# A change to a kernel

A Trainium2 kernel in Tile. Each change is traced through the code before it is run; then its result is given, and at the end why.

## The inputs

From the reference program:

~~~python
D_MODEL = 1024
BATCH = 1
SEQ = 512
DEPTH = 1
HEAD_DIM = 64
N_ATT_HEADS = 12
ATT_WIDTH = N_ATT_HEADS * HEAD_DIM
DILATED_PATTERNS = ((128, 1), (512, 4), (2048, 16))
ATT_BLOCK = 128
SSM_EXPAND = 2
SSM_INNER = SSM_EXPAND * D_MODEL
SSM_HEAD_DIM = 64
SSM_HEADS = SSM_INNER // SSM_HEAD_DIM
SSM_GROUPS = 8
SSM_STATE = 128
SSM_CONV = 4
SSM_CHUNK = 128
CONV_DIM = SSM_INNER + 2 * SSM_GROUPS * SSM_STATE
FFN_HIDDEN = 4 * D_MODEL
N_BRANCHES = 2
IN_SPLITS = (ATT_WIDTH, ATT_WIDTH, ATT_WIDTH, SSM_INNER, CONV_DIM, SSM_HEADS, N_BRANCHES * D_MODEL)
IN_PROJ_WIDTH = sum(IN_SPLITS)
RMS_EPS = 1e-6
D_MIX = D_MODEL
D_CONV = D_MIX // 2
D_RET = D_MIX - D_CONV
N_RET_HEADS = 4
RET_HEAD_DIM = D_RET // N_RET_HEADS
CONV_WIDTH = 31
CHUNK = 128
D_FF = ((8 * D_MODEL // 3 + 255) // 256) * 256
D_PLE = 256
ROPE_BASE = 10000.0
EPS = 1e-6
D_IN = 2 * D_CONV + 4 * D_RET
_drawn_inputs = setup_inputs
def setup_inputs(seed=0):
    out = dict(first_inputs(seed))
    for name, value in second_inputs(seed + 1).items():
        if name != "x":
            out[name + "_2"] = value
    return out
def setup_inputs(seed=0):
    import zlib
    import numpy as np
    out = dict(_drawn_inputs(seed))
    spreads = {}
    factors = {'b_gate': 8.0,
     'mix_pre_norm_2': 6.559,
     'conv_dw_b_2': 22.25,
     'conv_ln_w_2': 46.185,
     'conv_ln_b_2': 46.036,
     'mix_post_norm_2': 33.197,
     'ffn_pre_norm_2': 41.984,
     'ffn_post_norm_2': 174.815,
     'ple_post_norm_2': 200.0}
    for name, (base, spread) in spreads.items():
        noise = np.random.default_rng([zlib.crc32(name.encode()), seed]).standard_normal(out[name].shape)
        drawn = base * np.exp(spread * noise) if base else spread * noise
        out[name] = __import__('jax').numpy.asarray(drawn.astype(out[name].dtype))
    for name, factor in factors.items():
        out[name] = (out[name] * factor).astype(out[name].dtype)
    return out
~~~

## The kernel

This version passes the check below. Parts that the changes do not touch are left out, as marked.

~~~python
from contextlib import ExitStack
from types import SimpleNamespace
import concourse.bass as bass
import concourse.tile as tile
from concourse import mybir
from concourse._compat import with_exitstack
F32 = mybir.dt.float32
F32R = mybir.dt.float32r
AF = mybir.ActivationFunctionType
ALU = mybir.AluOpType
PSUM = bass.MemoryType.PSUM
P = 128
S = 512
D = 1024
NT = S // P
KD = D // P
EPS = 1e-6
Q0, K0, V0, Z0 = 0, 768, 1536, 2304
XBC0, B0, C0, DT0, G0 = 4352, 6400, 7424, 8448, 8480
N_HEADS = 12
GROUPS = 8
RET_SCALE = 128.0 ** -0.5
CONV2 = 31
D_FF2 = 2816
def alibi():
    def pow2(m):
        start = 2.0 ** (-8.0 / m)
        return [start ** (i + 1) for i in range(m)]
    return pow2(8) + pow2(16)[0::2][:4]
# ... lines 30 to 47 left out
    half = 64
# ... lines 49 to 59 left out
RET_CD = [(1.0 - 2.0 ** (-5.0 - h)) ** 128 for h in range(4)]
# ... lines 61 to 69 left out
):
    nc = tc.nc
    act, dve, pool, pe, dma = nc.scalar, nc.vector, nc.gpsimd, nc.tensor, nc.sync
    const = ctx.enter_context(tc.tile_pool(name="const", bufs=1))
    wp = ctx.enter_context(tc.tile_pool(name="wp", bufs=1))
    wrp = ctx.enter_context(tc.tile_pool(name="wrp", bufs=2))
    wsp = ctx.enter_context(tc.tile_pool(name="wsp", bufs=6))
    nbp = ctx.enter_context(tc.tile_pool(name="nbp", bufs=2))
    smp = ctx.enter_context(tc.tile_pool(name="smp", bufs=4))
    psp = ctx.enter_context(tc.tile_pool(name="psp", bufs=8, space=PSUM))
    def ps_tile(name):
        return psp.tile([P, 512], F32, tag="ps", name=name)
    def dump(name, ap):
        if dbg is not None and name in dbg:
            nc.sync.dma_start(dbg[name], ap)
    N = SimpleNamespace(extra=None, slots=0, pools=0)
    state = SimpleNamespace(clock=0.0, inside=False)
    L_SSD = (4.0, 7.0, 8.0, 7.0)
    L_ATT = (3.0, 5.0, 1.5, 3.0)
    tasks = []
    def cost(us):
        state.clock += us
    def run_stage(t):
        state.inside = True
        try:
            lat = next(t.gen)
            t.ready = state.clock + lat if lat >= 0 else t.ready - lat
        except StopIteration:
            t.done = True
            tasks.remove(t)
        state.inside = False
    def poll():
        if state.inside:
            return
        for t in list(tasks):
            while not t.done and t.ready <= state.clock and (t.after is None or t.after.done):
                run_stage(t)
    def side(gen, delay=0.0, after=None):
        t = SimpleNamespace(gen=gen, ready=state.clock + delay, done=False, after=after)
        tasks.append(t)
        return t
    def require(*ts):
        for t in ts:
            while not t.done:
                live = [q for q in tasks if q.after is None or q.after.done]
                nxt = min(live, key=lambda q: q.ready)
                state.clock = max(state.clock, nxt.ready)
                run_stage(nxt)
    def free_size(ap):
        n = 1
        for d in ap.shape[1:]:
            n *= d
        return n
    def mm(o, lhsT, rhs, start, stop):
        n, m = free_size(o), free_size(lhsT)
        if lhsT.dtype == F32R:
            cost(max(n, 256) / 2400.0)
        else:
            cost(max(4 * n, 256) / 2400.0 * (0.55 if m <= 64 else 1.0))
        pe.matmul(o, lhsT=lhsT, rhs=rhs, start=start, stop=stop)
    def tr(o, i, idn):
        cost(0.109)
        pe.transpose(o, i, idn)
    c0_sb = const.tile([P, 3 * P + 32 + P + 16], F32, name="c0_sb")
    dma.dma_start(c0_sb[:, 0:P], c0[:, 0:P])
    ident = c0_sb[:, 0:P]
    triu = c0_sb[:, P:2 * P]
    ones = c0_sb[:, 2 * P:3 * P]
    sel = const.tile([64, 32], F32R, name="sel")
    ones_r = const.tile([P, P], F32R, name="ones_r")
# ... lines 140 to 142 left out
    neghalf = const.tile([P, 1], F32, name="neghalf")
    dve.memset(neghalf, -0.5)
    eps_c = const.tile([P, 1], F32, name="eps_c")
    dve.memset(eps_c, EPS)
    def bcast_rows(v, n):
        return bass.AP(v.tensor, v.offset, [[0, P], [1, n]])
    def norm_vec(v, name):
        t = nbp.tile([P, D], F32, tag="nb", name=name)
        dma.dma_start(t, bcast_rows(v, D))
        return t
    def slot(name):
        N.slots += 1
        if N.extra is not None and N.slots % 8 >= 6:
            return N.extra.tile([P, 2, 1024], F32R, tag="wx", name=name)
        return wsp.tile([P, 2, 1024], F32R, tag="ws", name=name)
    lo_eng = {"e": dve}
    def split_weights(dst_hi, dst_lo, src):
        act.copy(dst_hi, src)
        lo_eng["e"].tensor_sub(dst_lo, src, dst_hi)
    def lo_on_pool(load):
        def f():
            lo_eng["e"] = pool
            r = load()
            lo_eng["e"] = dve
            return r
        return f
    def load_fm(pieces, nk, name):
        raw = wrp.tile([P, 2048], F32, tag="wr", name=f"{name}r")
# ... lines 171 to 176 left out
        slots = []
# ... lines 178 to 183 left out
    def load_tm(pieces, nk, per, name):
        raw = wrp.tile([P, 2048], F32, tag="wr", name=f"{name}r")
        width = sum(n for _, n in pieces)
        rv = raw[:, :nk * width].rearrange("p (k c) -> p k c", k=nk)
        c = 0
        for src, n in pieces:
            dma.dma_start(rv[:, :, c:c + n], src.rearrange("(k p) c -> p k c", p=P))
            c += n
        res = []
        for k in range(0, nk, per):
            m = min(per, nk - k)
            s = slot(f"{name}s{k}")
            v = s[:, :, :m * width].rearrange("p h (k c) -> p h k c", k=m)
            split_weights(v[:, 0], v[:, 1], rv[:, k:k + m, :])
            for j in range(m):
                res.append((v[:, 0, j, :], v[:, 1, j, :]))
        return res
    def fm_mm(ps, w, xf, ks, first=True, last=True, n0=0, n1=S):
        n = len(ks)
        for i, (kw, kx) in enumerate(ks):
            hi, lo = xf(kx, 0)[:, n0:n1], xf(kx, 1)[:, n0:n1]
            mm(ps[:, n0:n1], lhsT=w[:, 0, kw, :], rhs=hi, start=first and i == 0, stop=False)
            mm(ps[:, n0:n1], lhsT=w[:, 0, kw, :], rhs=lo, start=False, stop=False)
            mm(ps[:, n0:n1], lhsT=w[:, 1, kw, :], rhs=hi, start=False, stop=last and i == n - 1)
            poll()
    def tm_mm(ps, ws, xf, t, kx0=0, first=True, last=True):
        n = len(ws)
        for i, (hi, lo) in enumerate(ws):
            xh = xf(kx0 + i, 0)[:, t * P:(t + 1) * P]
            xl = xf(kx0 + i, 1)[:, t * P:(t + 1) * P]
            mm(ps, lhsT=xh, rhs=hi, start=first and i == 0, stop=False)
            mm(ps, lhsT=xh, rhs=lo, start=False, stop=False)
            mm(ps, lhsT=xl, rhs=hi, start=False, stop=last and i == n - 1)
            poll()
    def split_fm(dst, src):
        act.copy(dst[:, 0], src)
        dve.tensor_sub(dst[:, 1], src, dst[:, 0])
    units = []
    def unit(load, compute):
        units.append((load, compute))
    def step(fn):
        units.append((None, lambda _: fn()))
    AHEAD = 2
# ... lines 227 to 242 left out
    def rstd_of(parts, name):
        v = smp.tile([P, 1], F32, tag="ms", name=f"{name}v")
        if len(parts) == 2:
            dve.tensor_scalar(v, parts[0], parts[1], EPS, op0=ALU.add, op1=ALU.add)
        else:
            dve.tensor_scalar(v, parts[0], 1.0, EPS, op0=ALU.mult, op1=ALU.add)
        r = smp.tile([P, 1], F32, tag="rstd", name=f"{name}r")
        pool.tensor_tensor(r, v, neghalf, op=ALU.pow)
        return r
    def square_sum(src, junk, name):
        ss = smp.tile([P, 1], F32, tag="ss", name=f"{name}ss", bufs=8)
        act.activation(junk, src, AF.Square, scale=1.0 / 32.0, accum_out=ss)
        return ss
    def to_fm(src, u, t, name):
        for hf in range(2):
            ps = ps_tile(f"{name}{hf}")
            pv = ps.rearrange("p (k c) -> p k c", k=4)
            for k in range(4):
                tr(pv[:, k, :], src[:, (hf * 4 + k) * P:(hf * 4 + k + 1) * P], ident)
            sl = slice(hf * 4, hf * 4 + 4)
            act.copy(u[:, 0, sl, t * P:(t + 1) * P], pv)
            dve.tensor_sub(u[:, 1, sl, t * P:(t + 1) * P], pv, u[:, 0, sl, t * P:(t + 1) * P])
    def u_acc(u):
        return lambda k, hl: u[:, hl, k, :]
    up = ctx.enter_context(tc.tile_pool(name="up", bufs=1))
    spill = ctx.enter_context(tc.tile_pool(name="spill", bufs=1, space=bass.MemoryType.DRAM))
    wi = w_in[0]
    KK8 = [(k, k) for k in range(8)]
    held = {}
    def next_u(name):
        return up.tile([P, 2, KD, S], F32R, tag="U", name=name)
    def pools(stack, *specs):
        for name, bufs, *rest in specs:
            kw = {"side": rest[0]} if rest else {}
            N.pools += 1
            setattr(N, name, stack.enter_context(tc.tile_pool(name=f"{name}_{N.pools}", bufs=bufs, **kw)))
    def ld(w, c, n, r0=0, nk=8, name=""):
        return lambda: load_fm([(w[r0:r0 + nk * P, c:c + n], n)], nk, name)
    def ld2(a, b, name):
        return lambda: load_fm([a, b], 8, name)
    x_v = x[0].rearrange("(t p) d -> t p d", p=P)
    U = next_u("U1")
    XU = u_acc(U)
    u_ready = {}
    def norm_into(src, tmp, wb, u, t, name):
        ss = square_sum(src, tmp, name)
        r = rstd_of([ss], name)
        dve.scalar_tensor_tensor(tmp, src, r[:, 0:1], wb, op0=ALU.mult, op1=ALU.mult)
        yield 3.0
        to_fm(tmp, u, t, name)
    convT = const.tile([P, P], F32, name="convT")
    vecT = const.tile([P, 76], F32, name="vecT")
    dwT = const.tile([P, 124], F32, name="dwT")
    dskip = const.tile([P, 16], F32, name="dskip")
    dtb = const.tile([P, 32], F32, name="dtb")
    ea = const.tile([P, 32], F32, name="ea")
    vlds = ExitStack()
    vld = vlds.enter_context(tc.tile_pool(name="vld", bufs=1, side="right"))
    sv = SimpleNamespace()
    def load_vectors():
        dma.dma_start(c0_sb[:, P:], c0[:, P:])
        r0 = vld.tile([P, P], F32, name="r0")
        dma.dma_start(r0, conv_w[0].rearrange("t (b p) -> (t b) p", p=P))
        r1 = vld.tile([76, P], F32, name="r1")
# ... lines 307 to 311 left out
        r2 = vld.tile([124, P], F32, name="r2")
        dma.dma_start(r2, conv_dw_w_2[0].rearrange("t (b p) -> (t b) p", p=P))
        dcol = vld.tile([32, 1], F32, name="dcol")
# ... lines 315 to 317 left out
        sv.r0, sv.r1, sv.r2, sv.dcol = r0, r1, r2, dcol
    def small_vectors():
        r0, r1, r2, dcol = sv.r0, sv.r1, sv.r2, sv.dcol
# ... lines 321 to 325 left out
        dm = vld.tile([32, 16], F32, name="dm")
# ... lines 327 to 336 left out
    x0p = x0s.enter_context(tc.tile_pool(name="x0", bufs=4, side="right"))
    wb0 = nbp.tile([P, D], F32, tag="nb", name="wb_mix")
    xts = [x0p.tile([P, D], F32, tag="xt", name=f"x0_{t}") for t in range(NT)]
    dma.dma_start(xts[0], x_v[0])
    dma.dma_start(wb0, bcast_rows(norm_mix_pre_w, D))
    def first_norm(t):
        xn = x0p.tile([P, D], F32, tag="xn", name=f"xn_{t}", bufs=2)
        u_ready["U1", t] = side(norm_into(xts[t], xn, wb0, U, t, f"n0_{t}"))
    ph1 = ExitStack()
    dtp = ph1.enter_context(tc.tile_pool(name="dtp", bufs=1))
    acs = dtp.tile([P, NT, 32], F32, name="acs")
    dt_sb = dtp.tile([P, NT, 32], F32, name="dt_sb")
    wd = dtp.tile([P, NT, 32], F32, name="wd")
    etot = dtp.tile([P, NT, 32], F32, name="etot")
    A2 = dtp.tile([64, S], F32R, name="A2")
    att_dram = [spill.tile([P, S], F32, name=f"attd{m}") for m in range(KD)]
    gs_dram = [spill.tile([P, S], F32, name=f"gsd{m}") for m in range(KD)]
    att = ExitStack()
    ap_ = att.enter_context(tc.tile_pool(name="ap", bufs=1))
    qkp = att.enter_context(tc.tile_pool(name="qkp", bufs=2))
    scp = att.enter_context(tc.tile_pool(name="scp", bufs=2))
    c1_sb = ap_.tile([P, 2 * 896], F32, name="c1_sb")
    vT = ap_.tile([P, NT, 768], F32, name="vT")
    dtraw = ap_.tile([P, NT, 32], F32, name="dtraw")
    def dt_math():
        n = [P, NT, 32]
        def tmp(name):
            return ap_.tile(n, F32, name=name)
# ... lines 365 to 376 left out
        la = ap_.tile([P, NT, 2, 32], F32, name="la")
# ... lines 378 to 381 left out
        ps = ps_tile("dtps")
        pv = ps[:, 0:128].rearrange("p (c h) -> p c h", c=NT)
        pt = ps[:, 128:256].rearrange("p (c h) -> p c h", c=NT)
# ... lines 385 to 394 left out
        ah = ap_.tile([64, S], F32R, name="ah")
# ... lines 396 to 411 left out
    def v_compute1(ws):
        for t in range(NT):
            ps = ps_tile(f"v1_{t}")
            tm_mm(ps[:, 0:288], ws, XU, t)
            act.copy(vT[:, t, 512:768], ps[:, 0:256])
            dve.tensor_copy(dtraw[:, t, :], ps[:, 256:288])
        held["dt"] = side(dt_math())
    def load_v0():
        r = load_tm([(wi[0:512, V0:V0 + 512], 512)], 4, 2, "wv0")
        dma.dma_start(xts[1], x_v[1])
        r += load_tm([(wi[512:1024, V0:V0 + 512], 512)], 4, 2, "wv1")
        dma.dma_start(xts[2], x_v[2])
        dma.dma_start(xts[3], x_v[3])
        load_vectors()
        dma.dma_start(c1_sb, c1)
        return r
    def load_v1():
        r = []
        for j, (k0, nk) in enumerate(((0, 3), (3, 3), (6, 2))):
            rows = wi[k0 * P:(k0 + nk) * P]
            r += load_tm([(rows[:, V0 + 512:V0 + 768], 256), (rows[:, DT0:DT0 + 32], 32)], nk, nk, f"wv2{j}")
        return r
    unit(load_v0, v_compute0)
    unit(load_v1, v_compute1)
    AO = []
    slopes = alibi()
    OFF = [0, 128, 384, 768]
    def attention(qs, kk, kl, pr):
        ps_of = {}
        scs = []
        for e in range(2):
            h = 2 * pr + e
            G = scp.tile([P, 896], F32, tag="G", name=f"G{h}", bufs=1)
            dve.scalar_tensor_tensor(G, c1_sb[:, 0:896], -slopes[h], c1_sb[:, 896:1792], op0=ALU.mult, op1=ALU.add)
            sc = scp.tile([P, 1280], F32, tag=f"sc{e}", name=f"sc{h}", bufs=1)
            scs.append(sc)
            mx = smp.tile([P, NT], F32, tag="mx", name=f"mx{h}")
            ls = smp.tile([P, NT], F32, tag="ls", name=f"ls{h}")
# ... lines 450 to 473 left out
        for e in range(2):
# ... lines 475 to 478 left out
            PT = scp.tile([P, 1280], F32, tag=f"PT{e}", name=f"PT{h}", bufs=1)
# ... lines 480 to 495 left out
        ao = N.aop.tile([P, 2, S], F32R, tag="ao", name=f"ao{pr}")
        split_fm(ao, po)
        AO.append(ao)
    def qk_compute(pr):
        def f(ws):
            qs = [qkp.tile([P, S], F32R, tag=f"qs{e}", name=f"qs{pr}_{e}") for e in range(2)]
            kk = [qkp.tile([P, S], F32R, tag=f"kk{e}", name=f"kk{pr}_{e}") for e in range(2)]
            kl = qkp.tile([P, S], F32R, tag="kl", name=f"kl{pr}")
# ... lines 504 to 517 left out
    for pr in range(6):
        unit(ld2((wi[:, Q0 + pr * P:Q0 + (pr + 1) * P], P), (wi[:, K0 + pr * P:K0 + (pr + 1) * P], P), f"wqk{pr}"),
             qk_compute(pr))
    gt = {}
    def gate_compute(kind, i):
        def f(ws):
            for m in range(2):
# ... lines 525 to 527 left out
                if kind == 0:
                    t = N.gap.tile([P, S], F32, name=f"gt{blk}")
                else:
                    t = N.gp.tile([P, S], F32, tag="cv", name=f"gt{blk}")
# ... lines 532 to 534 left out
                else:
                    dma.dma_start(gs_dram[2 * i + m], t)
        return f
    def att_proj(i):
        def f(ws):
            require(*[held["att", pr] for pr in range(6)])
            for m in range(2):
                ps = ps_tile(f"ap{i}_{m}")
                fm_mm(ps, ws[m], lambda k, hl: AO[k][:, hl, :], [(k, k) for k in range(6)])
                t = gt[2 * i + m]
                dve.tensor_mul(t, ps, t)
                dma.dma_start(att_dram[2 * i + m], t)
        return f
    for i in range(4):
        unit(ld(wi, G0 + 256 * i, 256, name=f"wga{i}"), gate_compute(0, i))
    for i in range(4):
        unit(ld(w_att_proj[0], 256 * i, 256, nk=6, name=f"wap{i}"), att_proj(i))
    ssd = ExitStack()
    grp = ExitStack()
    def open_ssd():
        require(held["dt"])
        att.close()
        pools(ssd, ("yp", 8), ("accp", 1))
        N.ssm_acc = N.accp.tile([P, KD, S], F32, name="ssm_acc")
        pools(grp, ("gp", 2), ("g1", 1))
    step(open_ssd)
    Y = {}
    def conv_block(ps, blk, dst, name):
        acc = N.gp.tile([P, S], F32, tag="cv", name=f"cv{name}")
        act.activation(acc, ps, AF.Identity, scale=convT[:, 96 + blk:97 + blk], bias=conv_bT[:, blk:blk + 1])
        for j in range(1, 4):
            dve.scalar_tensor_tensor(acc[:, j:], ps[:, :S - j], convT[:, (3 - j) * 32 + blk:(3 - j) * 32 + blk + 1],
                                     acc[:, j:], op0=ALU.mult, op1=ALU.add)
        act.activation(dst, acc, AF.Silu)
    def ssd_group(g, xF, Bf, Cf, zs):
        gp, g1 = N.gp, N.g1
        hs = slice(4 * g, 4 * g + 4)
        xd = g1.tile([P, NT, 256], F32, tag="xd", name=f"xd{g}")
        xdd = g1.tile([P, 3, 256], F32, tag="xdd", name=f"xdd{g}")
        for cc in range(2):
            ps = ps_tile(f"xT{g}_{cc}")
            pv = ps.rearrange("p (c f) -> p c f", c=2)
            for c in range(2):
                for b in range(2):
                    tr(pv[:, c, b * P:(b + 1) * P], xF[:, b, (2 * cc + c) * P:(2 * cc + c + 1) * P], ident)
            p4 = ps.rearrange("p (c h q) -> p c h q", c=2, h=4)
            n = [P, 2, 4, 64]
            dve.tensor_tensor(xd[:, 2 * cc:2 * cc + 2].rearrange("p c (h q) -> p c h q", h=4), p4,
                              dt_sb[:, 2 * cc:2 * cc + 2, hs].unsqueeze(3).to_broadcast(n), op=ALU.mult)
            m = 2 - cc
            dve.tensor_tensor(xdd[:, 2 * cc:2 * cc + m].rearrange("p c (h q) -> p c h q", h=4), p4[:, 0:m],
                              wd[:, 2 * cc:2 * cc + m, hs].unsqueeze(3).to_broadcast([P, m, 4, 64]), op=ALU.mult)
        pb = ps_tile(f"bT{g}")
        for c in range(3):
            tr(pb[:, c * P:(c + 1) * P], Bf[:, c * P:(c + 1) * P], ident)
        BT = g1.tile([P, 384], F32, tag="BT", name=f"BT{g}")
        act.copy(BT, pb[:, 0:384])
        pc = ps_tile(f"cb{g}")
        for c in range(NT):
            sl = slice(c * P, (c + 1) * P)
            mm(pc[:, sl], lhsT=Bf[:, sl], rhs=Cf[:, sl], start=True, stop=True)
        cbm = g1.tile([P, NT, P], F32, tag="cbm", name=f"cbm{g}")
        dve.tensor_tensor(cbm, pc.rearrange("p (c l) -> p c l", c=NT), triu.unsqueeze(1).to_broadcast([P, NT, P]),
                          op=ALU.mult)
        def decays(b):
            Ms, Cs = [], []
            for e in range(2):
# ... lines 602 to 604 left out
                dec = gp.tile([P, NT, P], F32, tag="dec", name=f"dec{h}")
# ... lines 606 to 608 left out
                M = gp.tile([P, NT, P], F32, tag=f"M{e}", name=f"M{h}", bufs=1)
                dve.tensor_mul(M, dec, cbm)
                Cp = gp.tile([P, 384], F32, tag=f"Cp{e}", name=f"Cp{h}", bufs=1)
                act.activation(Cp, pr_[:, P:S], AF.Exp)
                pool.tensor_mul(Cp, Cp, Cf[:, P:S])
                Ms.append(M)
                Cs.append(Cp)
            return Ms, Cs
        nxt = decays(0)
        yield L_SSD[0]
        sa = ps_tile(f"sa{g}")
        sb = ps_tile(f"sb{g}")
# ... lines 621 to 623 left out
        pv = g1.tile([P, 3, 4, 64], F32, tag="pv", name=f"pv{g}")
        n = [P, 4, 64]
        act.copy(pv[:, 0], st[0].rearrange("p (h q) -> p h q", h=4))
        for c in (1, 2):
            dve.tensor_tensor(pv[:, c], pv[:, c - 1], etot[:, c, hs].unsqueeze(2).to_broadcast(n), op=ALU.mult)
            dve.tensor_add(pv[:, c], pv[:, c], st[c].rearrange("p (h q) -> p h q", h=4))
        yield L_SSD[1]
        ys = []
        for b in range(2):
# ... lines 633 to 647 left out
            yb = gp.tile([P, S], F32, tag="yb", name=f"yb{blk}")
            dve.scalar_tensor_tensor(yb, xF[:, b, :], dskip[:, blk:blk + 1], py, op0=ALU.mult, op1=ALU.add)
            dve.tensor_mul(yb, yb, zs[:, b, :])
            ys.append(yb)
            yield L_SSD[2] if b == 0 else 0.0
        sq = [gp.tile([P, S], F32, tag=f"sq{b}", name=f"sq{g}_{b}", bufs=1) for b in range(2)]
        for b in range(2):
            act.activation(sq[b], ys[b], AF.Square)
        pool.tensor_add(sq[0], sq[0], sq[1])
        yt = [N.yp.tile([P, 2, S], F32R, tag="y", name=f"y{2 * g + b}") for b in range(2)]
        sr = yt[1]
        split_fm(sr, sq[0])
        yield L_SSD[3]
        pn = ps_tile(f"gn{g}")
        mm(pn, lhsT=ones_r, rhs=sr[:, 0], start=True, stop=False)
# ... lines 663 to 666 left out
        for b in range(2):
            blk = 2 * g + b
            dve.scalar_tensor_tensor(ys[b], ys[b], ssm_wT[:, blk:blk + 1], rst, op0=ALU.mult, op1=ALU.mult)
            split_fm(yt[b], ys[b])
            Y[blk] = yt[b]
    def x_compute(g):
        def f(ws):
            xF = N.gp.tile([P, 2, S], F32, tag="xF", name=f"xF{g}")
            for b in range(2):
                ps = ps_tile(f"px{g}_{b}")
                fm_mm(ps, ws[b], XU, KK8)
                conv_block(ps, 2 * g + b, xF[:, b, :], f"x{g}{b}")
            held["x"] = xF
        return f
    def bc_compute(g):
        def f(ws):
            for j, nm in enumerate("BC"):
                t = N.gp.tile([P, S], F32, tag=nm, name=f"{nm}{g}")
                ps = ps_tile(f"p{nm}{g}")
                fm_mm(ps, ws[j], XU, KK8)
                conv_block(ps, 16 + 8 * j + g, t, f"{nm}{g}")
                held[nm] = t
        return f
    def z_compute(g):
        def f(ws):
            zs = N.gp.tile([P, 2, S], F32, tag="zs", name=f"zs{g}")
            for b in range(2):
                ps = ps_tile(f"pz{g}_{b}")
                fm_mm(ps, ws[b], XU, KK8)
                act.activation(zs[:, b, :], ps, AF.Silu)
            held["ssd", g] = side(ssd_group(g, held["x"], held["B"], held["C"], zs), 0.0, held.get(("ssd", g - 1)))
        return f
    def half_proj(i):
        def f(ws):
            require(*[held["ssd", g] for g in range(4)])
            for m in range(2):
                ps = ps_tile(f"sp{i}_{m}")
                fm_mm(ps, ws[m], lambda k, hl: Y[k][:, hl, :], KK8)
                act.copy(N.ssm_acc[:, 2 * i + m, :], ps)
        return f
    def gs_unit(i):
        unit(ld(wi, G0 + 1024 + 256 * i, 256, name=f"wgs{i}"), gate_compute(1, i))
    for g in range(GROUPS):
        unit(ld(wi, XBC0 + 256 * g, 256, name=f"wx{g}"), x_compute(g))
        unit(ld2((wi[:, B0 + g * P:B0 + (g + 1) * P], P), (wi[:, C0 + g * P:C0 + (g + 1) * P], P), f"wbc{g}"),
             bc_compute(g))
        if g == 4:
            gs_unit(0)
            for i in range(4):
                unit(ld(w_ssm_proj[0], 256 * i, 256, name=f"wsa{i}"), half_proj(i))
        unit(ld(wi, Z0 + 256 * g, 256, name=f"wz{g}"), z_compute(g))
    for i in range(1, 4):
        gs_unit(i)
    gts, outs, mxs, nts = ExitStack(), ExitStack(), ExitStack(), ExitStack()
    def open_mix():
        require(*[held["ssd", g] for g in range(4, 8)])
        grp.close()
        pools(outs, ("extra", 2, "right"))
        N.slots = 0
        pools(mxs, ("mixp", 8, "right"))
        pools(gts, ("gtp", 2))
    step(open_mix)
    MIX = []
    def ssm_proj(i):
        def f(ws):
            for m in range(2):
                b = 2 * i + m
                ga = N.gtp.tile([P, S], F32, tag="ga", name=f"ga{b}")
                dma.dma_start(ga, att_dram[b])
                gs = N.gtp.tile([P, S], F32, tag="gs", name=f"gs{b}")
                dma.dma_start(gs, gs_dram[b])
                ps = ps_tile(f"sq{b}")
                fm_mm(ps, ws[m], lambda k, hl: Y[8 + k][:, hl, :], KK8)
                acc = N.ssm_acc[:, b, :]
                dve.tensor_add(acc, ps, acc)
                dve.tensor_mul(acc, acc, gs)
                dve.tensor_add(acc, acc, ga)
                mx = N.mixp.tile([P, 2, S], F32R, tag="mix", name=f"mix{b}")
                split_fm(mx, acc)
                MIX.append(mx)
        return f
    for i in range(4):
        unit(ld(w_ssm_proj[0], 256 * i, 256, r0=1024, name=f"wsb{i}"), ssm_proj(i))
    H = []
    def open_out():
        gts.close()
        ssd.close()
        ph1.close()
        hp = ctx.enter_context(tc.tile_pool(name="hp", bufs=1))
        for t in range(NT):
            H.append(hp.tile([P, D], F32, name=f"h{t}"))
            dma.dma_start(H[t], x_v[t])
        pools(nts, ("ntp", 2), ("op", 1))
        N.wpost, N.wpre = norm_vec(norm_mix_post_w, "wpost1"), norm_vec(norm_ffn_pre_w, "wpre1")
        N.U = next_u("U2")
    step(open_out)
    def load_half(w, r0, nk, half, name):
        def f():
            r = []
            for k in range(0, nk, 4):
                m = min(4, nk - k)
                rows = w[r0 + k * P:r0 + (k + m) * P]
                r += load_tm([(rows[:, half * 512:(half + 1) * 512], 512)], m, 2, f"{name}_{half}_{k}")
            return r
        return f
    def finish(t, o, ss, wpre, u, name):
        r = rstd_of(ss, f"{name}p{t}")
        dve.scalar_tensor_tensor(H[t], o, r[:, 0:1], H[t], op0=ALU.mult, op1=ALU.add)
        src = H[t]
        if wpre is not None:
            s2 = square_sum(H[t], o, f"{name}q{t}")
            r = rstd_of([s2], f"{name}q{t}")
            dve.scalar_tensor_tensor(o, H[t], r[:, 0:1], wpre, op0=ALU.mult, op1=ALU.mult)
            src = o
        yield LAT_PRE if wpre is not None else LAT_RES
        to_fm(src, u, t, f"{name}f{t}")
    def evac_tm(o, ss, ps, t, half, first, last, name):
        if t not in o:
            o[t] = N.op.tile([P, D], F32, tag=f"o{t}", name=f"{name}o{t}")
        hs = slice(half * 512, (half + 1) * 512)
        sl = o[t][:, hs]
        if last:
            junk = N.ntp.tile([P, 512], F32, tag="junk", name=f"{name}j{half}{t}")
        if first and last:
            ss[t, half] = square_sum(ps, junk, f"{name}{half}{t}")
            dve.tensor_mul(sl, ps, N.wpost[:, hs])
        elif first:
            act.copy(sl, ps)
        else:
            dve.tensor_add(sl, ps, sl)
            if last:
                ss[t, half] = square_sum(sl, junk, f"{name}{half}{t}")
                dve.tensor_mul(sl, sl, N.wpost[:, hs])
    LAT_PRE, LAT_RES = 8.0, 4.0
    TILE_ORDER = ((0, 0), (0, 1), (1, 0), (1, 1), (0, 2), (0, 3), (1, 2), (1, 3))
    def tm_layer(w, slices, xf, key, name, between=None, drop_extra=False):
        o, ss = {}, {}
        last = len(slices) - 1
        def comp(si, half):
            k0, nk = slices[si]
            def f(ws):
                for t in range(NT):
                    ps = ps_tile(f"{name}{si}_{half}_{t}")
                    tm_mm(ps, ws, xf, t, kx0=k0)
                    evac_tm(o, ss, ps, t, half, si == 0, False, name)
            return f
        def comp_last(ws):
            k0, nk = slices[last]
            for half, t in TILE_ORDER:
                ps = ps_tile(f"{name}{last}_{half}_{t}")
                tm_mm(ps, ws[half * nk:(half + 1) * nk], xf, t, kx0=k0)
                evac_tm(o, ss, ps, t, half, last == 0, True, name)
                if half == 1:
                    u_ready[key, t] = side(finish(t, o[t], [ss[t, 0], ss[t, 1]], N.wpre, N.U, name))
        for si, (k0, nk) in enumerate(slices):
            if between is not None:
                between(si)
            loads = [load_half(w, k0 * P, nk, half, f"{name}w{si}") for half in range(2)]
            if si < last:
                for half in range(2):
                    unit(loads[half], comp(si, half))
            else:
                def load_last():
                    r = loads[0]() + loads[1]()
                    if drop_extra:
                        N.extra = None
                    return r
                unit(load_last, comp_last)
    def split_run(slots, key, name):
        xf = u_acc(N.U)
        pss = [ps_tile(f"{name}{m}") for m in range(len(slots))]
        for n0 in (0, 256):
            require(*[u_ready[key, t] for t in range(n0 // P, n0 // P + 2)])
            for m, w in enumerate(slots):
                fm_mm(pss[m], w, xf, KK8, n0=n0, n1=n0 + 256)
        return pss
    tm_layer(w_out[0], [(0, 8)], lambda k, hl: MIX[k][:, hl, :], "U2", "wo")
    ffn = ExitStack()
    R = {}
    def relu_sq(ps, m):
        rt = N.rtp.tile([P, S], F32, tag="rt", name=f"rt{m}")
        act.activation(rt, ps, AF.Relu)
        dve.tensor_mul(rt, rt, ps)
        r = N.rp.tile([P, 2, S], F32R, tag="r", name=f"r{m}")
        split_fm(r, rt)
        R[m] = r
    def open_ffn():
        mxs.close()
        pools(ffn, ("rp", 12), ("rtp", 2))
    def up_first(ws):
        open_ffn()
        for m, ps in enumerate(split_run(ws, "U2", "upf")):
            relu_sq(ps, m)
    def up_compute(i):
        def f(ws):
            for m in range(2):
                ps = ps_tile(f"up{i}_{m}")
                fm_mm(ps, ws[m], u_acc(N.U), KK8)
                relu_sq(ps, 2 * i + m)
        return f
    def up_between(si):
        n = {0: (2, 5), 1: (5, 9), 2: (9, 13), 3: (13, 16)}[si]
        if si == 0:
            unit(lambda: ld(w_up[0], 0, 256, name="wup0")() + ld(w_up[0], 256, 256, name="wup1")(), up_first)
        for i in range(*n):
            unit(ld(w_up[0], 256 * i, 256, name=f"wup{i}"), up_compute(i))
        if si == 3:
            step(next_ffn)
    def next_ffn():
        N.wpost, N.wpre = norm_vec(norm_ffn_post_w, "wpost2"), norm_vec(mix_pre_norm_2, "wpre2")
        N.U = next_u("U3")
    tm_layer(w_down[0], [(8 * s, 8) for s in range(4)], lambda k, hl: R[k][:, hl, :], "U3", "dn", between=up_between,
             drop_extra=True)
    w2 = w_in_2[0]
    b2, b2t = ExitStack(), ExitStack()
    PADC = CONV2 - 1
    YC, YR = {}, {}
    def open_b2():
        ffn.close()
        N.extra = None
        nts.close()
        outs.close()
        pools(b2, ("yrp", 8))
        pools(b2t, ("c2p", 1), ("cvp", 1), ("rqp", 2), ("rt1", 2))
        c2_sb = N.c2p.tile([P, 2052], F32, name="c2_sb")
        dma.dma_start(c2_sb, c2)
        N.COS, N.SIN = c2_sb[:, 0:512], c2_sb[:, 512:1024]
        N.DECT = [c2_sb[:, 1024 + h * P:1024 + (h + 1) * P] for h in range(4)]
        N.QDEC = [c2_sb[:, 1536 + h * P:1536 + (h + 1) * P] for h in range(4)]
        N.KDEC = [c2_sb[:, 2048 + h:2049 + h] for h in range(4)]
        N.u_cv = [N.cvp.tile([P, PADC + S], F32, name=f"ucv{b}") for b in range(4)]
        for b in range(4):
            dve.memset(N.u_cv[b][:, 0:PADC], 0.0)
        N.cacc = [N.cvp.tile([P, S], F32, name=f"cacc{b}") for b in range(4)]
        N.v2 = N.cvp.tile([P, NT, 512], F32, name="v2")
    def glu(b, pa, pb):
        sg = N.rt1.tile([P, S], F32, tag="sg", name=f"sg{b}")
        act.activation(sg, pb, AF.Sigmoid)
        dve.tensor_mul(N.u_cv[b][:, PADC:], pa, sg)
    NPT = 4
    CONV_STEP = 1.0
    def conv_taps():
        u_cv, cacc, rt1 = N.u_cv, N.cacc, N.rt1
        def wcol(k, b):
            return dwT[:, 4 * k + b:4 * k + b + 1]
        for b in range(4):
            if b == 2:
                while "u23" not in held:
                    yield 1.0
            act.activation(cacc[b], u_cv[b][:, PADC:], AF.Identity, scale=wcol(PADC, b), bias=dw_bT[:, b:b + 1])
            accp = rt1.tile([P, S], F32, tag="accp", name=f"accp{b}", bufs=1)
            done = 0
            n_dve = PADC - NPT
            for k in range(n_dve):
                dve.scalar_tensor_tensor(cacc[b], u_cv[b][:, k:k + S], wcol(k, b), cacc[b], op0=ALU.mult, op1=ALU.add)
                if (k + 1) * NPT // n_dve > done:
                    kp = n_dve + done
                    if done == 0:
                        act.activation(accp, u_cv[b][:, kp:kp + S], AF.Identity, scale=wcol(kp, b))
                    else:
                        prod = rt1.tile([P, S], F32, tag="prod", name=f"prod{b}_{kp}", bufs=1)
                        act.activation(prod, u_cv[b][:, kp:kp + S], AF.Identity, scale=wcol(kp, b))
                        pool.tensor_add(accp, accp, prod)
                    done += 1
                yield -CONV_STEP
            pool.tensor_add(cacc[b], cacc[b], accp)
            if b == 1:
                sm = u_cv[0][:, 0:S]
                pool.tensor_add(sm, cacc[0], cacc[1])
            elif b > 1:
                dve.tensor_add(sm, sm, cacc[b])
        yield 2.5
        ps = ps_tile("lnmu")
        mm(ps, lhsT=ones, rhs=sm, start=True, stop=True)
# ... lines 941 to 946 left out
        dve.tensor_add(sq[0], sq[0], sq[2])
        yield 5.5
        ps = ps_tile("lnvar")
        mm(ps, lhsT=ones, rhs=sq[0], start=True, stop=True)
        act.activation(sq[1], ps, AF.Ln, scale=1.0 / 512.0, bias=eps_c[:, 0:1])
        act.activation(sq[1], sq[1], AF.Exp, scale=-0.5)
        for b in range(4):
            dve.tensor_mul(cacc[b], cacc[b], sq[1])
            act.activation(cacc[b], cacc[b], AF.Silu, scale=ln_wT[:, b:b + 1], bias=ln_bT[:, b:b + 1])
            y = N.yrp.tile([P, 2, S], F32R, tag="yr", name=f"yc{b}")
            split_fm(y, cacc[b])
            YC[b] = y
    def u_first(ws):
        pss = split_run(ws, "U3", "u2f")
        open_b2()
        for b in range(2):
            glu(b, pss[b], pss[2 + b])
        held["conv"] = side(conv_taps(), 2.0)
    def u_second(ws):
        pss = []
        for m in range(4):
            ps = ps_tile(f"u2s{m}")
            fm_mm(ps, ws[m], u_acc(N.U), KK8)
            pss.append(ps)
        for b in range(2):
            glu(2 + b, pss[b], pss[2 + b])
        held["u23"] = True
    def ld_u(i):
        return lambda: (ld(w2, 256 * i, 256, name=f"w2a{i}")() + ld(w2, 512 + 256 * i, 256, name=f"w2b{i}")())
    unit(ld_u(0), u_first)
    unit(ld_u(1), u_second)
    def v2_compute(ws):
        for t in range(NT):
            ps = ps_tile(f"v2_{t}")
            tm_mm(ps, ws, u_acc(N.U), t)
            act.copy(N.v2[:, t, :], ps)
    def load_v2():
        return (load_tm([(w2[0:512, 2048:2560], 512)], 4, 2, "w2v0")
                + load_tm([(w2[512:1024, 2048:2560], 512)], 4, 2, "w2v1"))
    unit(lo_on_pool(load_v2), v2_compute)
    def rotary(dst, ps, name):
        tmp = N.rt1.tile([P, S], F32, tag="rtmp", name=f"rtmp{name}", bufs=1)
        act.copy(tmp[0:64], ps[64:128])
        act.copy(tmp[64:128], ps[0:64])
        dve.tensor_mul(dst, ps, N.COS)
        pool.tensor_mul(tmp, tmp, N.SIN)
        dve.tensor_add(dst, dst, tmp)
    def retention(h, q, k, sg):
        rt1 = N.rt1
        v = [N.v2[:, c, h * P:(h + 1) * P] for c in range(NT)]
        pk = ps_tile(f"kT{h}")
        for c in range(3):
            tr(pk[:, c * P:(c + 1) * P], k[:, c * P:(c + 1) * P], ident)
        kT = rt1.tile([P, 384], F32, tag="kT", name=f"kT{h}", bufs=1)
        act.activation(kT, pk[:, 0:384], AF.Identity, scale=N.KDEC[h])
        pss = ps_tile(f"rs{h}")
        for c in range(NT):
            sl = slice(c * P, (c + 1) * P)
            mm(pss[:, sl], lhsT=k[:, sl], rhs=q[:, sl], start=True, stop=True)
        sd = rt1.tile([P, NT, P], F32, tag="sd", name=f"sd{h}", bufs=1)
        dve.tensor_tensor(sd, pss.rearrange("p (c l) -> p c l", c=NT), N.DECT[h].unsqueeze(1).to_broadcast([P, NT, P]),
                          op=ALU.mult)
        qd = rt1.tile([P, 3, P], F32, tag="qd", name=f"qd{h}", bufs=1)
        pool.tensor_tensor(qd, q[:, P:S].rearrange("p (c l) -> p c l", c=3),
                           N.QDEC[h].unsqueeze(1).to_broadcast([P, 3, P]), op=ALU.mult)
        yield 1.5
        pst = ps_tile(f"rst{h}")
        for c in range(3):
            mm(pst[:, c * P:(c + 1) * P], lhsT=kT[:, c * P:(c + 1) * P], rhs=v[c], start=True, stop=True)
        st = rt1.tile([P, 3, P], F32, tag="st", name=f"st{h}", bufs=1)
        act.copy(st[:, 0], pst[:, 0:P])
        for c in (1, 2):
            dve.scalar_tensor_tensor(st[:, c], st[:, c - 1], RET_CD[h], pst[:, c * P:(c + 1) * P], op0=ALU.mult,
                                     op1=ALU.add)
        yield 2.5
        po = ps_tile(f"ro{h}")
        for c in range(NT):
            sl = slice(c * P, (c + 1) * P)
            mm(po[:, sl], lhsT=v[c], rhs=sd[:, c, :], start=True, stop=(c == 0))
            if c:
                mm(po[:, sl], lhsT=st[:, c - 1, :], rhs=qd[:, c - 1, :], start=False, stop=True)
        sq = rt1.tile([P, S], F32, tag="rsq", name=f"rsq{h}", bufs=1)
        act.activation(sq, po, AF.Square)
        ro = rt1.tile([P, S], F32, tag="rof", name=f"rof{h}", bufs=1)
        dve.tensor_mul(ro, po, sg)
        yield 1.5
        pn = ps_tile(f"rn{h}")
        mm(pn, lhsT=ones, rhs=sq, start=True, stop=True)
        act.activation(sq, pn, AF.Ln, scale=1.0 / 128.0, bias=eps_c[:, 0:1])
        act.activation(sq, sq, AF.Exp, scale=-0.5)
        pool.tensor_mul(ro, ro, sq)
        y = N.yrp.tile([P, 2, S], F32R, tag="yr", name=f"yr{h}")
        split_fm(y, ro)
        YR[h] = y
    def start_ret(h):
        held["ret", h] = side(retention(h, held["rq", h], held["rk", h], held["hg", h]), 4.0, held.get(("ret", h - 1)))
    def rqk_compute(h):
        def f(ws):
            q = N.rqp.tile([P, S], F32, tag="rq", name=f"rq{h}")
            k = N.rqp.tile([P, S], F32, tag="rk", name=f"rk{h}")
            for j, dst in enumerate((q, k)):
                ps = ps_tile(f"rqk{h}_{j}")
                fm_mm(ps, ws[j], u_acc(N.U), KK8)
                rotary(dst, ps, f"{h}{j}")
            held["rq", h], held["rk", h] = q, k
            if ("hg", h) in held:
                start_ret(h)
        return f
    def hg_compute(i):
        def f(ws):
            for m in range(2):
                h = 2 * i + m
                ps = ps_tile(f"hg{h}")
                fm_mm(ps, ws[m], u_acc(N.U), KK8)
                sg = N.rqp.tile([P, S], F32, tag="hg", name=f"hg{h}")
                act.activation(sg, ps, AF.Silu)
                held["hg", h] = sg
                if ("rq", h) in held:
                    start_ret(h)
        return f
    for i in range(2):
        unit(lo_on_pool(ld(w2, 2560 + 256 * i, 256, name=f"w2g{i}")), hg_compute(i))
        for h in (2 * i, 2 * i + 1):
            unit(ld2((w2[:, 1024 + h * P:1024 + (h + 1) * P], P), (w2[:, 1536 + h * P:1536 + (h + 1) * P], P),
                     f"w2qk{h}"), rqk_compute(h))
    def open_wo2():
        N.wpost, N.wpre = norm_vec(mix_post_norm_2, "wpost3"), norm_vec(ffn_pre_norm_2, "wpre3")
        N.U = next_u("U4")
    step(open_wo2)
    wo2 = w_out_2[0]
    o4, ss4, pw = {}, {}, {}
    WO2 = [(half, t) for half in range(2) for t in range(NT)]
    def load_wo2(r0):
        def f():
            r = []
            for half in range(2):
                r += load_tm([(wo2[r0:r0 + 512, half * 512:(half + 1) * 512], 512)], 4, 2, f"wo2{r0}_{half}")
            return r
        return f
    def wo2_ret(ws):
        xf = lambda k, hl: YR[k][:, hl, :]
        require(*[held["ret", h] for h in range(3)])
        for half, t in WO2[:6]:
            pw[half, t] = ps_tile(f"wo2_{half}_{t}")
            tm_mm(pw[half, t], ws[4 * half:4 * half + 3], xf, t, last=False)
        require(held["ret", 3])
        for half, t in WO2[:6]:
            tm_mm(pw[half, t], ws[4 * half + 3:4 * half + 4], xf, t, kx0=3, first=False, last=False)
        held["wo2"] = ws
    def wo2_conv(ws):
        require(held["conv"])
        b2t.close()
        pools(b2, ("ntp", 2))
        pools(ctx, ("op", 1, "right"))
        w_ret = held["wo2"]
        for half, t in TILE_ORDER:
            if (half, t) not in pw:
                pw[half, t] = ps_tile(f"wo2_{half}_{t}")
                tm_mm(pw[half, t], w_ret[4 * half:4 * half + 4], lambda k, hl: YR[k][:, hl, :], t, last=False)
            tm_mm(pw[half, t], ws[4 * half:4 * half + 4], lambda k, hl: YC[k][:, hl, :], t, first=False)
            evac_tm(o4, ss4, pw[half, t], t, half, True, True, "wo2")
            if half == 1:
                u_ready["U4", t] = side(finish(t, o4[t], [ss4[t, 0], ss4[t, 1]], N.wpre, N.U, "c"))
    unit(load_wo2(512), wo2_ret)
    unit(load_wo2(0), wo2_conv)
    f2 = ExitStack()
    R2 = {}
    def open_f2():
        b2.close()
        pools(ctx, ("ntp", 2), ("extra", 2))
        N.slots = 0
        pools(f2, ("rp2", 13), ("rtp2", 2))
    def gated(pg, pu, m):
        rt = N.rtp2.tile([P, S], F32, tag="rt2", name=f"rt2_{m}")
        act.activation(rt, pg, AF.Silu)
        dve.tensor_mul(rt, rt, pu)
        r = N.rp2.tile([P, 2, S], F32R, tag="r2", name=f"r2_{m}")
        split_fm(r, rt)
        R2[m] = r
    def ld_gu(m):
        return ld2((w_ffn_gate_2[0][:, m * P:(m + 1) * P], P), (w_ffn_up_2[0][:, m * P:(m + 1) * P], P), f"wgu{m}")
    def gu_first(ws):
        pss = split_run(ws, "U4", "guf")
        open_f2()
        for m in range(2):
            gated(pss[2 * m], pss[2 * m + 1], m)
    def gu_compute(m):
        def f(ws):
            pg = ps_tile(f"gg{m}")
            fm_mm(pg, ws[0], u_acc(N.U), KK8)
            pu = ps_tile(f"gu{m}")
            fm_mm(pu, ws[1], u_acc(N.U), KK8)
            gated(pg, pu, m)
        return f
    def pp_load():
        N.pt = N.rp2.tile([P, NT, 256], F32, tag="r2", name="pt")
        dma.dma_start(N.pt, p_2[0, 0].rearrange("(t p) d -> p t d", p=P))
    def pp_compute(ws):
        pT = []
        for k in range(2):
            ps = ps_tile(f"ppT{k}")
            for t in range(NT):
                tr(ps[:, t * P:(t + 1) * P], N.pt[:, t, k * P:(k + 1) * P], ident)
            v = N.rp2.tile([P, 2, S], F32R, tag="r2", name=f"pT{k}")
            split_fm(v, ps)
            pT.append(v)
        N.pp = [N.rp2.tile([P, D], F32, tag="r2", name=f"pp{t}") for t in range(NT)]
        for half in range(2):
            hs = slice(half * 512, (half + 1) * 512)
            for t in range(NT):
                ps = ps_tile(f"pp{half}{t}")
                tm_mm(ps, [(hi[:, hs], lo[:, hs]) for hi, lo in ws], lambda k, hl: pT[k][:, hl, :], t)
                act.copy(N.pp[t][:, hs], ps)
    def next_f2():
        N.wpost, N.wpre = norm_vec(ffn_post_norm_2, "wpost4"), None
        N.U = next_u("U5")
    def gu_between(si):
        n = {0: (2, 9), 1: (9, 17), 2: (17, 22)}[si]
        if si == 0:
            unit(lambda: ld_gu(0)() + ld_gu(1)(), gu_first)
        for m in range(*n):
            unit(ld_gu(m), gu_compute(m))
        if si == 2:
            step(next_f2)
            unit(lambda: load_tm([(w_ple_proj_2[0], D)], 2, 1, "wpp"), pp_compute)
        elif si == 1:
            step(pp_load)
    tm_layer(w_ffn_down_2[0], [(0, 8), (8, 8), (16, 6)], lambda k, hl: R2[k][:, hl, :], "U5", "d2",
             between=gu_between)
    out_v = out[0].rearrange("(t p) d -> t p d", p=P)
    o5, ss5 = {}, {}
    def open_ple():
        N.wpost = norm_vec(ple_post_norm_2, "wpost5")
    step(open_ple)
    def ple_compute(ws):
        for half, t in TILE_ORDER:
            if half == 0:
                require(u_ready["U5", t])
                o5[t] = N.op.tile([P, D], F32, tag=f"o{t}", name=f"pleo{t}")
                ss5[t] = []
            end = half == 1 and t == NT - 1
            for c0_, c1_ in (((512, 768), (768, 1024)) if end else ((half * 512, (half + 1) * 512),)):
                ps = ps_tile(f"ple{c0_}_{t}")
                w = slice(c0_ - half * 512, c1_ - half * 512)
                tm_mm(ps[:, 0:c1_ - c0_], [(hi[:, w], lo[:, w]) for hi, lo in ws[8 * half:8 * half + 8]], u_acc(N.U), t)
                sl = o5[t][:, c0_:c1_]
                act.activation(sl, ps[:, 0:c1_ - c0_], AF.Sigmoid)
                dve.tensor_mul(sl, sl, N.pp[t][:, c0_:c1_])
                junk = N.ntp.tile([P, 512], F32, tag="junk", name=f"plej{c0_}{t}")
                ss5[t].append(square_sum(sl, junk[:, 0:c1_ - c0_], f"ple{c0_}{t}"))
                dve.tensor_mul(sl, sl, N.wpost[:, c0_:c1_])
            if half == 1:
                parts = ss5[t]
                if end:
                    s01 = smp.tile([P, 1], F32, tag="ss", name="s01", bufs=8)
                    dve.tensor_add(s01, parts[0], parts[1])
                    parts = [s01, parts[2]]
                r = rstd_of(parts, f"e{t}")
                for hs in (slice(0, 512), slice(512, 1024)):
                    dve.scalar_tensor_tensor(H[t][:, hs], o5[t][:, hs], r[:, 0:1], H[t][:, hs], op0=ALU.mult, op1=ALU.add)
                    dma.dma_start(out_v[t][:, hs], H[t][:, hs])
    loads5 = [load_half(w_ple_gate_2[0], 0, 8, half, "wpg") for half in range(2)]
    unit(lambda: loads5[0]() + loads5[1](), ple_compute)
    run_units()
    f2.close()
_INS = ['x', 'norm_mix_pre_w', 'w_in', 'b_gate', 'conv_w', 'conv_b', 'dt_bias', 'a_log', 'd_skip', 'ssm_norm_w',
        'w_att_proj', 'w_ssm_proj', 'w_out', 'norm_mix_post_w', 'norm_ffn_pre_w', 'w_up', 'w_down',
        'norm_ffn_post_w', 'p_2', 'mix_pre_norm_2', 'w_in_2', 'conv_dw_w_2', 'conv_dw_b_2', 'conv_ln_w_2',
        'conv_ln_b_2', 'w_out_2', 'mix_post_norm_2', 'ffn_pre_norm_2', 'w_ffn_gate_2', 'w_ffn_up_2',
        'w_ffn_down_2', 'ffn_post_norm_2', 'w_ple_gate_2', 'w_ple_proj_2', 'ple_post_norm_2']
_OUTS = [((1, 512, 1024), 'float32')]
def kernel(**inputs):
# ... lines 1219 to 1227 left out
    for name, a in given.items():
        arrays[f"in_{name}_dram"] = a
        args.append(nc.dram_tensor(f"in_{name}_dram", a.shape, _mybir.dt.from_np(a.dtype), kind="ExternalInput").ap())
    for i, (shape, dtype) in enumerate(_OUTS):
        dt = _mybir.dt.from_np(_np.dtype(dtype))
        args.append(nc.dram_tensor(f"out_{i}_dram", shape, dt, kind="ExternalOutput").ap())
# ... lines 1234 to 1239 left out
~~~

## The check

Each version is built for the chip and then run in the instruction-level simulator with its race detector on. The run must end, and the outputs must be finite and agree with the reference within bounds. A version can fail by a data race, a semaphore race, a deadlock, NaN or inf, wrong values, a read of memory that it has not written, or a refusal by the build. The simulator fills memory that was never written with NaN and refuses most reads of bytes that still belong to an earlier tile. Tile gives a tile its slot at its first write; tiles of one tag take their slots in the order in which the code first writes them, while other ready work may be reordered; a deadlock over slots is found when the kernel is built. The race detector takes semaphore waits and drains, with what follows from them, as order. Queue order serves between TensorE's matmuls and transposes, except in the row-tile case below; on another engine it does not order a compute instruction's write after an earlier compute instruction's read, whatever the distance. It also counts as data races, when nothing orders them, two engines on one PSUM bank and 32-partition quadrant, reads included; two matmuls from different row tiles of one tiling mode into one bank and quadrant; and two Pool instructions in which different Q7 cores both read or both write the same 16 partitions, the cores being counted from each operand's start partition. A wait on an engine's compute instruction covers its earlier compute instructions. Most reads of SBUF or PSUM bytes last written under another tensor's name are refused, padding included.

## Change 1, to the kernel above

~~~diff
--- before.py
+++ after.py
@@ -899,6 +899,9 @@
             dve.memset(N.u_cv[b][:, 0:PADC], 0.0)
         N.cacc = [N.cvp.tile([P, S], F32, name=f"cacc{b}") for b in range(4)]
         N.v2 = N.cvp.tile([P, NT, 512], F32, name="v2")
+        N.pT = [N.yrp.tile([P, 2, S], F32R, tag="yr", name=f"pT{k}") for k in range(2)]
+        N.pt = nbp.tile([P, D], F32, tag="nb", name="pt")
+        dma.dma_start(N.pt.rearrange("p (t d) -> p t d", t=NT), p_2[0, 0].rearrange("(t p) d -> p t d", p=P))
     def glu(b, pa, pb):
         sg = N.rt1.tile([P, S], F32, tag="sg", name=f"sg{b}")
         act.activation(sg, pb, AF.Sigmoid)
@@ -1048,6 +1051,8 @@
                 ps = ps_tile(f"rqk{h}_{j}")
                 fm_mm(ps, ws[j], u_acc(N.U), KK8)
                 rotary(dst, ps, f"{h}{j}")
+            if h == 3:
+                held["pT"] = side(pp_transpose())
             held["rq", h], held["rk", h] = q, k
             if ("hg", h) in held:
                 start_ret(h)
@@ -1069,6 +1074,26 @@
         for h in (2 * i, 2 * i + 1):
             unit(ld2((w2[:, 1024 + h * P:1024 + (h + 1) * P], P), (w2[:, 1536 + h * P:1536 + (h + 1) * P], P),
                      f"w2qk{h}"), rqk_compute(h))
+    pp_dram = [spill.tile([P, D], F32, name=f"ppd{t}") for t in range(NT)]
+    def pp_transpose():
+        for k in range(2):
+            ps = ps_tile(f"ppT{k}")
+            for t in range(NT):
+                tr(ps[:, t * P:(t + 1) * P], N.pt[:, t * 256 + k * P:t * 256 + (k + 1) * P], ident)
+            split_fm(N.pT[k], ps)
+        yield 0.0
+    def pp_compute(ws):
+        require(held["pT"])
+        pT = N.pT
+        for half in range(2):
+            hs = slice(half * 512, (half + 1) * 512)
+            for t in range(NT):
+                ps = ps_tile(f"pp{half}{t}")
+                tm_mm(ps, [(hi[:, hs], lo[:, hs]) for hi, lo in ws], lambda k, hl: pT[k][:, hl, :], t)
+                o = N.rt1.tile([P, S], F32, tag="sg", name=f"ppo{half}{t}")
+                act.copy(o, ps)
+                dma.dma_start(pp_dram[t][:, hs], o)
+    unit(lambda: load_tm([(w_ple_proj_2[0], D)], 2, 1, "wpp"), pp_compute)
     def open_wo2():
         N.wpost, N.wpre = norm_vec(mix_post_norm_2, "wpost3"), norm_vec(ffn_pre_norm_2, "wpre3")
         N.U = next_u("U4")
@@ -1115,7 +1140,7 @@
         b2.close()
         pools(ctx, ("ntp", 2), ("extra", 2))
         N.slots = 0
-        pools(f2, ("rp2", 13), ("rtp2", 2))
+        pools(f2, ("rp2", 12), ("rtp2", 2))
     def gated(pg, pu, m):
         rt = N.rtp2.tile([P, S], F32, tag="rt2", name=f"rt2_{m}")
         act.activation(rt, pg, AF.Silu)
@@ -1139,24 +1164,9 @@
             gated(pg, pu, m)
         return f
     def pp_load():
-        N.pt = N.rp2.tile([P, NT, 256], F32, tag="r2", name="pt")
-        dma.dma_start(N.pt, p_2[0, 0].rearrange("(t p) d -> p t d", p=P))
-    def pp_compute(ws):
-        pT = []
-        for k in range(2):
-            ps = ps_tile(f"ppT{k}")
-            for t in range(NT):
-                tr(ps[:, t * P:(t + 1) * P], N.pt[:, t, k * P:(k + 1) * P], ident)
-            v = N.rp2.tile([P, 2, S], F32R, tag="r2", name=f"pT{k}")
-            split_fm(v, ps)
-            pT.append(v)
         N.pp = [N.rp2.tile([P, D], F32, tag="r2", name=f"pp{t}") for t in range(NT)]
-        for half in range(2):
-            hs = slice(half * 512, (half + 1) * 512)
-            for t in range(NT):
-                ps = ps_tile(f"pp{half}{t}")
-                tm_mm(ps, [(hi[:, hs], lo[:, hs]) for hi, lo in ws], lambda k, hl: pT[k][:, hl, :], t)
-                act.copy(N.pp[t][:, hs], ps)
+        for t in range(NT):
+            dma.dma_start(N.pp[t], pp_dram[t])
     def next_f2():
         N.wpost, N.wpre = norm_vec(ffn_post_norm_2, "wpost4"), None
         N.U = next_u("U5")
@@ -1168,8 +1178,6 @@
             unit(ld_gu(m), gu_compute(m))
         if si == 2:
             step(next_f2)
-            unit(lambda: load_tm([(w_ple_proj_2[0], D)], 2, 1, "wpp"), pp_compute)
-        elif si == 1:
             step(pp_load)
     tm_layer(w_ffn_down_2[0], [(0, 8), (8, 8), (16, 6)], lambda k, hl: R2[k][:, hl, :], "U5", "d2",
              between=gu_between)
~~~

### Trace

1. The diff, hunk by hunk.
 - `open_b2`: two tiles `N.pT` of tag `yr` (pool `yrp`, 8 slots), one tile `N.pt` of tag `nb` (pool `nbp`, 2 slots), one DMA of `p_2` into `N.pt`.
 - `rqk_compute`: at `h == 3` a side task `pp_transpose()` is queued before `start_ret(3)`.
 - New unit before `open_wo2`: `pp_dram` (4 DRAM tiles), `pp_transpose` (2 PSUM tiles, writes `N.pT`), `pp_compute` (8 PSUM tiles, `rt1` tag `sg`, 8 stores).
 - `open_f2`: `rp2` goes from 13 to 12 slots.
 - `pp_load`: the old compute goes; four `r2` tiles are filled from `pp_dram`.
 - `gu_between`: the old unit and the `si == 1` step go; `pp_load` follows `next_f2` at `si == 2`.

2. `N.pt` shape and slot. `[P, 1024]` viewed with t=4 gives `[P, 4, 256]`, the shape of the source view. The transposes read columns `t*256 + k*128`, at most 3*256+128+128 = 1024. Does a `nb` slot come free? `wpost2` and `wpre2` are last used in the `"dn"` layer and its `finish` tasks, and `split_run(ws, "U3", "u2f")` requires all four before `open_b2()`. Later `wpost3` and `wpre3` need slots. `open_wo2` is coded after `require(held["pT"])`, so the readers of `N.pt` are already in the code. No cycle here.

3. Names. `pp_transpose` is defined below `rqk_compute`, but the call happens in `run_units()`, after both definitions. `held["pT"]` is set in `rqk_compute(3)`, a unit ahead of `pp_compute`.

4. DRAM round trip. Each `pp_dram[t]` gets columns 0:512 at half 0 and 512:1024 at half 1, then is read whole. A DMA that reads another's output needs a wait on its completion, as the Trainium skill's page "DMA: Bandwidth & Descriptors" says. These are tiles, so their dependencies are tracked and waited on. All bytes are written before the read.

5. `sg` tag: 2 slots, four earlier `glu` tiles read at once by `dve.tensor_mul`, then eight `ppo` tiles, each freed by its store. `b2t.close()` comes later, in `wo2_conv`. The store is an SBUF-to-DRAM DMA of F32, legal on the sync queue.

6. `rp2` at 12. Before slice 0 of the down layer, m = 0..8 are written (9 live). Slice 0 frees 0..7; then 9..16 make 9 live. Slice 1 frees 8..15; then 17..21 make 6 live, and `pp` adds 4, so 10. This fits in 12.

7. `yr` tag: `YC` 4, `YR` 4, `pT` 2 make 10 tiles on 8 slots. Who frees a slot? `YR[k]` and `YC[k]` are last read in `wo2_conv` (the tiles (1,2) and (1,3) not in `pw` read all four `YR` there). `pT[0]` and `pT[1]` are last read in `pp_compute`. So only `pT` can free slots before `wo2_conv`. Both `pT` tiles must be among the first eight written. Seven others written first would leave `pT[1]` ninth. The order depends on the `state.clock` model, so it has to be counted.

8. Clock, with 0 at `side(conv_taps(), 2.0)`. Each k step of `fm_mm` or `tm_mm` costs 3*512/2400 = 0.64, then polls. Polls: `u_second` 32, `v2` to 64, hg0 to 80, qk0 to 96, qk1 to 112, hg1 to 128, qk2 to 144, qk3 to 160. Conv yields 26 times per block, 104 in all, each adding 1.0. It reaches its `yield 2.5` stage at ready = 106; `u23` is set at about 20, before it is tested at 54.

9. Retention costs from the printed calls: stage 1 is 3*0.109 + 4*0.2133 = 1.180, stage 2 is 0.64, stage 3 is 7*0.2133 = 1.493, stage 4 is 0.853; total 4.167.
 - ret0: ready 61.44+4 = 65.44; stages at polls 103, 106, 110, 113.
 - ret1: queued at 74.99, ready 78.99; stages at polls 117, 120, 124, 127. Extra so far is 8.334.
 - qk2 ends at 92.16+8.334 = 100.494, so ret2 is ready at 104.494.

10. The polls of qk3.
 - 151: clock 104.974, ret2 stage 1, to 106.154, next ready 107.654.
 - 152: 106.794, conv passes its taps, ready 109.294.
 - 154: 108.074, ret2 stage 2, to 108.714, ready 111.214.
 - 155: 109.354, conv `lnmu` (2048/2400 = 0.853), to 110.208. Part of this stage is left out; if it holds no yield and no costed matmul, `yield 5.5` gives ready 115.708.
 - 157: 111.488, ret2 stage 3, to 112.981, ready 114.481.
 - 160: 114.901, conv not ready; ret2 stage 4 runs, to 115.754, and writes `YR[2]`.

 At the end of qk3 the clock is 115.754, and `YR` 0, 1, 2 hold three `yr` slots.

11. Now `held["pT"] = side(pp_transpose())` has ready = 115.754, and ret3 has 119.754. `pp_compute` begins with `require(held["pT"])`, and `require` picks `min(live, key=lambda q: q.ready)`. Conv, at 115.708, is the smaller, so its last stage runs first and writes `YC` 0..3. A plain `poll()` would also take conv first, since it is earlier in `tasks`. Seven slots are then held; `pT[0]` is the eighth and `pT[1]` the ninth.

12. Can anything free a slot for `pT[1]`? `pT[0]` is read by every group of `pp_compute`, including the last. Each group also needs `pT[1]` before its PSUM tile can be evacuated. With 8 PSUM slots on tag `ps` and eight `pp` tiles coming first in write order, none is evacuated. `YR[0..2]` and `YC` wait for `wo2_conv`, whose PSUM tiles are later and whose groups need `YR[3]`. `YR[3]` is itself a later tile of tag `yr`. The cycle closes: `pT[1]` waits for a reader that waits for `pT[1]` or for a tile behind it. Reordering of ready work does not help, since none of those readers can become ready.

13. How firm is the order? The margin is 0.05. A hidden yield inside the left-out lines of `conv_taps` would move `YC` after `pT`. Then `pT` would be fourth and fifth, and the later `YC` and `YR[3]` would wait only for `pp_compute`, which could run. `run_units` is also left out and might add cost; any added clock before this point favours conv finishing first as well.

14. Weighing. Shapes, names, DRAM order, `nb`, `sg` and `rp2` close. The one fault is ten `yr` tiles over eight slots with `pT[1]` written ninth, after three `YR` and four `YC`. The forecast is a slot deadlock found at the build, with the left-out conv lines as the main doubt.

Verdict before the run: it deadlocks (chance of passing: 30 in 100).

### Result

The version deadlocked.

~~~text
DeadlockException: Deadlock detected!
Tile wgu0r_9900 (needed by I-9901, InstDMACopy from kernel.py::175) is waiting for a slot of tag 'wr' of pool 'wrp' (bufs=2); all of that tag's slots are held by wo20_0r_9718, wo20_1r_9726.
Tile wo20_0s0_9720 (needed by I-9721, InstTensorCopy from kernel.py::160) is waiting for a slot of tag 'ws' of pool 'wsp' (bufs=6); all of that tag's slots are held by wo2512_0s0_9574, wo2512_0s2_9577, wo2512_1s0_9582, wo2512_1s2_9585, wpps0_9486, wpps1_9489.
Tile wpost4_12332 (needed by I-12333, InstDMACopy from kernel.py::151) is waiting for a slot of tag 'nb' of pool 'nbp' (bufs=2); all of that tag's slots are held by wpost3_9895, wpre3_9897.
Tile pT1_8758 (needed by I-9770, InstTensorCopy from kernel.py::219) is waiting for a slot of tag 'yr' of pool 'yrp_14' (bufs=8); all of that tag's slots are held by pT0_8757, yc0_9740, yc1_9745, yc2_9750, yc3_9755, yr0_9365, yr1_9474, yr2_9709.
Tile rn3_9874 (needed by I-9875, InstMatmult from kernel.py::129) is waiting for a slot of tag 'ps' of pool 'psp' (bufs=8); all of that tag's slots are held by pp00_9772, pp01_9782, pp02_9807, pp03_9817, pp10_9835, pp11_9845, pp12_9867, ppT1_9765.
If the tiles on a line above must be live at the same time, raise bufs= for their tag or give some of them another tag.
  line 1242, in kernel: with _tile.TileContext(nc, schedule_with_timeline_sim=True) as tc:
~~~

## Trying a fix

Steps 11 and 12 found it: `pT1_8758` waits while tag `yr` (bufs=8) is held by `pT0_8757`, `yc0` to `yc3` and `yr0` to `yr2`. `if h == 3` queues the transposes too late; they must write both `pT` tiles before any `YC` or `YR`, without enlarging `yrp`.

~~~diff
--- before.py
+++ after.py
@@ -1052,5 +1052,5 @@
                 fm_mm(ps, ws[j], u_acc(N.U), KK8)
                 rotary(dst, ps, f"{h}{j}")
-            if h == 3:
+            if h == 0:
                 held["pT"] = side(pp_transpose())
             held["rq", h], held["rk", h] = q, k
~~~

The transposes now run at a poll in `qk1`, before ret0 writes `YR[0]` or conv writes `YC[0]`. Six slots remain for eight tiles; the last two wait for `pp_compute`, whose operands, PSUM tiles and `sg` copies need none of them. If `YR[2]` is the ninth, `rof` of ret3 waits and can keep one PSUM slot, leaving seven. No space is added. The left-out lines of `run_units` and `conv_taps` remain a doubt, as does a later fault so far hidden. Chance of passing: 85 in 100.

The patched version passed the check.

The run confirms that `if h == 0` cures the fault in the check; the patched version was not run on a chip. It adds no wait by hand and keeps the whole change. It gives up two `yr` slots from `qk1` until `pp_compute` has read `pT`. "must write both `pT` tiles before any `YC` or `YR`" is too strong: both need only be among the first eight. The forecast's doubt about left-out lines named no fault.

## Why change 1 failed

By the check's rule a slot is taken at first write, and tiles of one tag are first written in code order. Before the change tag `yr` had eight tiles for eight slots, so none waited for another's reader. With ten, the ninth and tenth need holders whose last readers can run without them; `pp_compute` is such a reader only once both `pT` tiles are written.

On a chip. The build stops while the instructions are being ordered, so no program exists and nothing reaches a chip.

The trace in hindsight. The forecast of a slot deadlock was right, with the real cause. Steps 7 to 12 decided it, by ready times 115.708 against 115.754, and the order of the ids agrees.

Step 12 is false in "eight `pp` tiles coming first in write order": seven `pp` tiles and `ppT1` held the `ps` slots, and `rn3` came before `pp13`.

Step 13's doubt about a hidden yield in `conv_taps` is settled by the ids, since conv did finish first. Its remark that later `YC` and `YR[3]` tiles would wait only for `pp_compute`, which could run, is borne out in kind by the patched version, where `pT` is written first. Steps 8 to 11 rested on left-out lines of `conv_taps` and `run_units`; `retention` is printed in full.

To carry over. When a change leaves a tag with more tiles than `bufs`, count all tiles of the tag, order them by first write (including tasks that `require` pulls forward), and check that for each tile past the last slot some holder's last reader can run before that tile is written.
